# A change to a kernel

A Trainium2 kernel in Tile for eight cores. Each change is traced through the code before it is run; then its result is given, and at the end why.

## The inputs

From the reference program:

~~~python
D_MODEL = 1024
BATCH = 1
SEQ = 1024
DEPTH = 2
CHUNK = 64
N_META = 16
EPS = 1e-6
GLA_HEADS = 4
GLA_DV = D_MODEL // 2 // GLA_HEADS
GLA_DK = GLA_DV // 2
GLA_LOWRANK = 16
GLA_TAU = 16.0
FOX_DH = 64
FOX_HEADS = D_MODEL // 2 // FOX_DH
Q_BLOCK = 128
FORGET_BIAS_INIT = 4.0
D_FF = 128 * (-(-8 * D_MODEL // (3 * 128)))
CONV_W = 3
GLA_WIDTH = GLA_HEADS * GLA_DV
FOX_WIDTH = FOX_HEADS * FOX_DH
MIX_WIDTH = GLA_WIDTH + FOX_WIDTH
IN_SIZES = (GLA_HEADS * GLA_DK, GLA_HEADS * GLA_DK, GLA_WIDTH, GLA_WIDTH, GLA_LOWRANK,
            FOX_WIDTH, FOX_WIDTH, FOX_WIDTH, FOX_HEADS)
N_IN = sum(IN_SIZES)
kernel_name = "hymba_style_gla_fox_convffn_streaming"
_drawn_inputs = setup_float32
def setup_float32(seed: int = 0) -> dict:
    key = jax.random.key(0)
    ks = jax.random.split(key, 16)
    def nrm(k, shape, scale):
        return jax.random.normal(k, shape, jnp.float32) * scale
    return {
        'x': nrm(ks[0], (BATCH, SEQ, D_MODEL), 1.0),
        'meta_tokens': nrm(ks[1], (N_META, D_MODEL), 1.0),
        'attn_norm': 1.0 + nrm(ks[2], (DEPTH, D_MODEL), 0.02),
        'w_in': nrm(ks[3], (DEPTH, D_MODEL, N_IN), D_MODEL ** -0.5),
        'w_alpha_up': nrm(ks[4], (DEPTH, GLA_LOWRANK, GLA_HEADS * GLA_DK), GLA_LOWRANK ** -0.5),
        'b_alpha': nrm(ks[5], (DEPTH, GLA_HEADS * GLA_DK), 0.1),
        'b_forget': FORGET_BIAS_INIT + nrm(ks[6], (DEPTH, FOX_HEADS), 0.5),
        'gla_norm': 1.0 + nrm(ks[7], (DEPTH, GLA_WIDTH), 0.02),
        'fox_norm': 1.0 + nrm(ks[8], (DEPTH, FOX_WIDTH), 0.02),
        'w_out': nrm(ks[9], (DEPTH, MIX_WIDTH, D_MODEL), MIX_WIDTH ** -0.5),
        'ffn_norm': 1.0 + nrm(ks[10], (DEPTH, D_MODEL), 0.02),
        'w_up': nrm(ks[11], (DEPTH, D_MODEL, 2 * D_FF), D_MODEL ** -0.5),
        'conv_w': nrm(ks[12], (DEPTH, CONV_W, 2 * D_FF), CONV_W ** -0.5),
        'conv_b': nrm(ks[13], (DEPTH, 2 * D_FF), 0.02),
        'w_down': nrm(ks[14], (DEPTH, D_FF, D_MODEL), D_FF ** -0.5),
        'final_norm': 1.0 + nrm(ks[15], (D_MODEL,), 0.02),
    }
def setup_float32(seed=0):
    import zlib
    import numpy as np
    out = dict(_drawn_inputs(seed))
    spreads = {}
    factors = {'gla_norm': 5.837,
     'fox_norm': 3.224,
     'ffn_norm': 3.241,
     'conv_b': 3.03,
     'final_norm': 2.872}
    for name, (base, spread) in spreads.items():
        noise = np.random.default_rng([zlib.crc32(name.encode()), seed]).standard_normal(out[name].shape)
        drawn = base * np.exp(spread * noise) if base else spread * noise
        out[name] = __import__('jax').numpy.asarray(drawn.astype(out[name].dtype))
    for name, factor in factors.items():
        out[name] = (out[name] * factor).astype(out[name].dtype)
    return out
def setup_inputs():
    return {k: jnp.asarray(v).astype(jnp.bfloat16) for k, v in setup_float32(0).items()}
~~~

## The kernel

This version passes the check below. Parts that the changes do not touch are left out, as marked.

~~~python
import numpy as np
import ml_dtypes
import concourse.bass as bass
import concourse.tile as tile
from concourse import mybir
from concourse.kernels.custom_comms.operand import get_peer_info
from concourse.libnrt import PhysicalAddress, logical_to_physical_core_id
F32 = mybir.dt.float32
BF = mybir.dt.bfloat16
ACT = mybir.ActivationFunctionType
ALU = mybir.AluOpType
AX = mybir.AxisListType
D = 1024
FF = 2816
EPS = 1e-6
NEG = -1e30
META, HALO, OWN, T = 0, 16, 20, 148
GQ, GK, GV, GR, GL, FQ, FK, FV, FG = 0, 256, 512, 1024, 1536, 1552, 2064, 2576, 3088
RING = 22
def input_shard_spec():
    return {"fox_norm": (None, ("core_a", "core_b", "hbm"))}
def _consts():
# ... lines 23 to 35 left out
    c[66, 896:1024] = -1.0
    return c.astype(ml_dtypes.bfloat16)
def _consts32():
    c = np.zeros((8, 128, 328), np.float32)
    for r in range(8):
# ... lines 41 to 53 left out
        c[r, :, 312:328] = k2
    return c
def _turns():
    c = np.zeros((8, 128, 236), np.float32)
    for r in range(8):
        turn = (np.arange(22) + 2 * (11 * r // 8)) % 22
        for at, n, groups in ((0, 126, (16, 38, 104)), (126, 110, range(0, 110, 22))):
            src = np.arange(n)
            for g in groups:
                src[g:g + 22] = g + turn
            c[r, src, at + np.arange(n)] = 1
    return c.astype(ml_dtypes.bfloat16)
class K:
    pass
def kernel(tc, ins, outs):
    nc = tc.nc
    V, S, P, PE = nc.vector, nc.scalar, nc.gpsimd, nc.tensor
    out = outs[0]
    pid = nc.sync.partition_id()
    LNEXP, SILU = "natural_log_exp_and_others", "silu_and_others"
    def after(inst, on, why):
        tc.add_manual_dep(getattr(inst, "ins", inst), getattr(on, "ins", on).name,
                          mybir.DependencyInfo(mybir.DependencyClass.Sync, mybir.DependencyReason.DATA), reason=why)
# ... lines 77 to 82 left out
    with ExitStack() as es:
        cst = es.enter_context(tc.sbuf_pool(name="cst", bufs=1))
        wp = es.enter_context(tc.sbuf_pool(name="wp", bufs=RING))
        rot = es.enter_context(tc.sbuf_pool(name="rot", bufs=3))
        ps = es.enter_context(tc.psum_pool(name="ps", bufs=3))
        psv = es.enter_context(tc.psum_pool(name="psv", bufs=2))
        pacc = es.enter_context(tc.psum_pool(name="pacc", bufs=1))
        def pt(shape, dt=F32):
            return ps.tile(shape, dt, tag="ps", name="ps")
        def pd(shape, dt=F32):
            return psv.tile(shape, dt, tag="psv", name="psv")
        def warm(n, bank=None, src=None):
            bank = pt([128, 512]) if bank is None else bank
            src = cb if src is None else src
            for _ in range(n):
                PE.matmul(bank[:, 0:384], src[:, 0:128], src[:, 0:384], start=True, stop=True)
        def ring():
            return wp.tile([128, 2048], BF, tag="w", name="w")
# ... lines 101 to 103 left out
        def queued(d):
            if len(loads) >= 3:
                after(d, loads[-3], "loads in flight")
            if holds:
                after(d, holds.pop(), "the exchange first")
            loads.append(d)
        def wload_in(i, name, c0):
            t = ring()
            w = t[:].rearrange("p (k c) -> p k c", k=8)
            d = nc.sync.dma_start(out=w, in_=ins[name][i, :, bass.ds(c0, 256)].rearrange("(k p) c -> p k c", p=128))
            queued(d)
            return w
        def wload_rows(i, name, r0):
            t = ring()
            w = t[:].rearrange("p (k c) -> p k c", k=2)
            queued(nc.sync.dma_start(out=w, in_=ins[name][i, bass.ds(r0, 256), :].rearrange("(k p) c -> p k c", p=128)))
            return w
        cb = cst.tile([128, 1152], BF, name="cb")
        xo = ring()[:, 0:1024]
        xm = ring()[0:20, 0:1024]
        rows = [cst.tile([128, 128], BF, tag=f"rows{j}", name="rows") for j in range(4)]
        c32 = cst.tile([128, 328], F32, name="c32t")
        wsm = cst.tile([128, 16, 24], BF, name="wsm")
        wa = cst.tile([16, 2, 256], BF, name="wa")
        bfo = cst.tile([128, 16], BF, name="bfo")
        fg = cst.tile([64, 2], BF, name="fg")
        fgf = cst.tile([64, 2], F32, name="fgf")
        vt = cst.tile([128, 396], F32, name="vt")
        turns = cst.tile([128, 236], BF, name="turns")
# ... lines 133 to 137 left out
        nc.scalar.dma_start(out=xm[0:16, :], in_=ins["meta_tokens"][:, :])
        def vrows(eng, j, at, src, n):
            eng.dma_start(out=rows[j][at:at + n, :], in_=src)
        def vec2(name):
            return ins[name].rearrange("i (b p) -> (i b) p", p=128)
        vrows(nc.scalar, 0, 0, vec2("attn_norm"), 16)
        nc.scalar.dma_start(out=wsm[:, 0:8, 0:16], in_=ins["w_in"][0, :, GL:GL + 16].rearrange("(k p) c -> p k c", p=128))
# ... lines 145 to 165 left out
        h = cst.tile([128, 8, T], F32, name="h")
        xn = cst.tile([128, 8, T], BF, name="xn")
        va = cst.tile([128, 9, 128], BF, name="va")
        pm = cst.tile([128, 528], BF, name="pm")
        mt = cst.tile([128, 8, 9], F32, name="mt")
        nmm = cst.tile([128, 1], BF, name="nmm")
        zt = cst.tile([128, 312], F32, name="zt")
        yg = cst.tile([128, 4, T], BF, name="yg")
        ee = cst.tile([128, 2, T], F32, name="ee")
        epsb = cst.tile([128, 1], F32, name="epsb")
        s1 = cst.tile([67, 8, 3, T], BF, name="s1")
        s2 = cst.tile([64, 8, T], BF, name="s2")
        ytok = cst.tile([128, 1024], BF, name="ytok")
        finrow = cst.tile([128, 1024], BF, name="finrow")
        V.memset(pm[:], 0.0)
        V.memset(epsb[:], EPS)
        V.memset(s1[64:67, :, 0:2, :], 0.0)
        V.memset(nmm[:], 0.0)
        dummy = cst.tile([1, 2], F32, name="dummy")
# ... lines 185 to 197 left out
        P.tensor_scalar(out=s1[64:67, :, 0, :], in0=s1[64:67, :, 0, :], scalar1=0.0, scalar2=c32[64:67, 13:14], op0=ALU.mult, op1=ALU.add)
        P.memset(mt[:], NEG)
        P.tensor_copy(out=fgf[:], in_=fg[:])
        P.memset(va[:, :, 64:128], 1.0)
        P.memset(va[:, 8, 0:64], 0.0)
        def columns(parts):
            p = pd([128, 396])
            runs = []
            for j, a, z, c in parts:
                by = turns[0:126, 0:126] if j == 1 else turns[0:110, 126:236] if j == 2 else cb[a:z, a:z]
                PE.matmul(p[:, c:c + z - a], rows[j][a:z, :], by, start=True, stop=True)
                if runs and runs[-1][1] == c:
                    runs[-1][1] = c + z - a
                else:
                    runs.append([c, c + z - a])
            for c, z in runs:
                V.tensor_copy(out=vt[:, c:z], in_=p[:, c:z])
        def cwcol(i, j, b):
            c = (i * 3 + j) * 44 + b
            c = 158 + c if c < 110 else 136 + c - 110 if c < 132 else 268 + c - 132 if c < 260 else 28 + c - 260
            return vt[:, c:c + 1]
        vec = []
        for i in range(2):
# ... lines 221 to 226 left out
        bufs = []
        for i in range(2):
            b = K()
            b.flat = cst.tile([128, 4096], BF, tag=f"r1_{i}", name="r1")
# ... lines 231 to 233 left out
            b.g = cst.tile([128, 8, 130], F32, tag=f"g_{i}", name="g")
            b.r2 = cst.tile([128, 8, T], BF, tag=f"r2_{i}", name="r2")
            bufs.append(b)
        warm(19, src=pm)
        xh = [xo, xm]
        sq0 = rot.tile([128, 8, T], BF, tag="sq", name="sq", bufs=1)[:].rearrange("p a b -> p (a b)")
        ss0 = cst.tile([128, 8], F32, name="ss0")
        dia = cst.tile([128, 4, 128], BF, name="dia")
        V.memset(ss0[:], 1.0)
        for j, n in ((0, 128), (1, 20)):
            S.activation(out=sq0[0:n, 0:512], in_=xh[j][0:n, 0:512], func=ACT.Square, accum_out=ss0[0:n, 2 * j:2 * j + 1])
            V.tensor_tensor_reduce(out=sq0[0:n, 512:1024], in0=xh[j][0:n, 512:1024], in1=xh[j][0:n, 512:1024], scale=1.0, scalar=0.0,
                                   op0=ALU.mult, op1=ALU.add, accum_out=ss0[0:n, 2 * j + 1:2 * j + 2])
        V.tensor_tensor(out=ss0[:, 4:6], in0=ss0[:, 0:4:2], in1=ss0[:, 1:4:2], op=ALU.add)
        act(out=ss0[:, 6:8], in_=ss0[:, 4:6], func=ACT.Ln, scale=1.0 / 1024, bias=epsb[:, 0:1])
        act(out=ss0[:, 6:8], in_=ss0[:, 6:8], func=ACT.Exp, scale=-0.5)
        columns([(0, 0, 16, 0)])
        warm(3, src=pm)
        for j, n in ((0, 128), (1, 20)):
            V.tensor_scalar(out=dia[0:n, 2 * j, 0:n], in0=ident[0:n, 0:n], scalar1=ss0[0:n, 6 + j:7 + j], scalar2=None, op0=ALU.mult)
# ... lines 254 to 256 left out
        px = [pt([128, 2, 128]), pd([128, 2, 128])] + [pacc.tile([128, 512], F32, tag=f"acc{a}", name="acc")[:, 0:256].rearrange("p (a b) -> p a b", a=2)
                                                       for a in range(2)]
        pm20 = pd([128, 8, 20])
        for k in range(8):
            for z in range(2):
# ... lines 262 to 266 left out
        hal = cst.tile([128, 8, 4], F32, name="hal")
        V.tensor_tensor(out=xn[:, :, META:HALO], in0=pm20[:, :, 0:16], in1=gb0.to_broadcast([128, 8, 16]), op=ALU.mult)
        V.tensor_scalar(out=hal[:], in0=pm20[:, :, 16:20], scalar1=m1, scalar2=None, op0=ALU.mult)
        V.scalar_tensor_tensor(out=hal[:], in0=pm20[:, :, 12:16], scalar=m0, in1=hal[:], op0=ALU.mult, op1=ALU.add)
        V.tensor_tensor(out=xn[:, :, HALO:OWN], in0=hal[:], in1=gb0.to_broadcast([128, 8, 4]), op=ALU.mult)
# ... lines 272 to 275 left out
        def residual_in():
            pr, pm_ = pt([128, 8, 128], BF), pd([128, 8, 20], BF)
            for k in range(8):
                PE.transpose(pr[:, k, :], xo[:, k * 128:(k + 1) * 128], ident)
            for k in range(8):
                PE.transpose(pm_[:, k, :], xm[:, k * 128:(k + 1) * 128], cb[0:20, 0:20])
            V.tensor_copy(out=h[:, :, META:HALO], in_=pm_[:, :, 0:16])
            V.tensor_scalar(out=h[:, :, HALO:OWN], in0=pm_[:, :, 16:20], scalar1=m1, scalar2=None, op0=ALU.mult)
            V.scalar_tensor_tensor(out=h[:, :, HALO:OWN], in0=h[:, :, HALO - 4:HALO], scalar=m0,
                                   in1=h[:, :, HALO:OWN], op0=ALU.mult, op1=ALU.add)
            S.activation(out=h[:, :, OWN:T], in_=pr[:], func=ACT.Copy)
        ORDER = (3, 0, 4, 5, 1, 6, 7, 2)
        def rms(gain, c0=0, c1=T, between=None):
            n = c1 - c0
            sq = rot.tile([128, 8, T], BF, tag="sq", name="sq", bufs=1)
            hg = rot.tile([128, 4, T], F32, tag="sg", name="sg", bufs=1)
            for a, b in ((0, 3), (3, 6), (6, 8)):
                S.activation(out=sq[:, a:b, c0:c1], in_=h[:, a:b, c0:c1], func=ACT.Square)
            for k in range(3):
                P.tensor_scalar(out=hg[:, k, 0:n], in0=h[:, k, c0:c1], scalar1=gain[:, k:k + 1], scalar2=None, op0=ALU.mult)
            warm(7)
            pv = pt([128, T])
            for k in range(8):
                PE.matmul(pv[:, 0:n], o1024, sq[:, k, c0:c1], start=k == 0, stop=k == 7)
            warm(5) if between is None else between()
            rs = rot.tile([128, T], F32, tag="rs", name="rs", bufs=2)
            act(out=rs[:, 0:n], in_=pv[:, 0:n], func=ACT.Ln, bias=epsb[:, 0:1])
            act(out=rs[:, 0:n], in_=rs[:, 0:n], func=ACT.Exp, scale=-0.5)
            for k in ORDER:
                if k < 3:
                    P.tensor_tensor(out=xn[:, k, c0:c1], in0=hg[:, k, 0:n], in1=rs[:, 0:n], op=ALU.mult)
                else:
                    V.scalar_tensor_tensor(out=xn[:, k, c0:c1], in0=h[:, k, c0:c1], scalar=gain[:, k:k + 1],
                                           in1=rs[:, 0:n], op0=ALU.mult, op1=ALU.mult)
        def proj(w, bi, pool=pt):
            p = pool([128, T])
            for k in range(8):
                PE.matmul(p[:], w[:, k, bi * 128:(bi + 1) * 128], xn[:, k, :], start=k == 0, stop=k == 7)
            return p
        def layer(i, cc):
            v, b = vec[i], bufs[i]
            last = i == 1
            if i == 1:
                rms(v.attn)
            wk, wq_, wv_ = (wk_first if i == 0 and c0 == FK else [wload_in(i, "w_in", c0 + half * 256) for half in range(2)]
                            for c0 in (FK, FQ, FV))
            wgk = wload_in(i, "w_in", GK)
            wgv = [wload_in(i, "w_in", GV)]
            wgv.append(wload_in(i, "w_in", GV + 256))
            if i == 1:
                wgq = wload_in(i, "w_in", GQ)
                wr = [wload_in(i, "w_in", GR + half * 256) for half in range(2)]
            pl, pb0, pb1 = pt([128, T]), pt([128, T]), pd([128, T])
            for z, k in enumerate(ORDER if i == 1 else range(8)):
                PE.matmul(pb0[:], wk[0][:, k, 0:128], xn[:, k, :], start=z == 0, stop=z == 7)
# ... lines 331 to 333 left out
            glr = rot.tile([16, T], BF, tag="glr", name="glr", bufs=1)
            ez = rot.tile([128, 312], F32, tag="ez", name="ez", bufs=1)
            ls = rot.tile([128, 312], F32, tag="ls", name="ls", bufs=1)
            nlf = rot.tile([128, 16], BF, tag="nlf", name="nlf", bufs=1)
            bc = rot.tile([128, 2, T], F32, tag="bc", name="bc", bufs=1)
            ex = rot.tile([128, 2, T], F32, tag="ex", name="ex", bufs=1)
            dec = rot.tile([128, 2, 2], F32, tag="dec", name="dec", bufs=1)
            bend = bc[:, :, OWN:T].rearrange("p a (c t) -> p a c t", c=2)[:, :, :, 63]
            def logsig(c0, c1):
                S.activation(out=ez[:, c0:c1], in_=zt[:, c0:c1], func=ACT.Abs)
                act(out=ez[:, c0:c1], in_=ez[:, c0:c1], func=ACT.Exp, scale=-1.0)
                act(out=ez[:, c0:c1], in_=ez[:, c0:c1], func=ACT.Ln, bias=1.0)
                V.scalar_tensor_tensor(out=ls[:, c0:c1], in0=zt[:, c0:c1], scalar=0.0, in1=ez[:, c0:c1], op0=ALU.min, op1=ALU.subtract)
            def forget():
                pf = pd([128, 16])
                for k in range(8):
                    PE.matmul(pf[:, 0:8], xn[:, k, OWN:T], v.wsm[:, k, 16:24], start=k == 0, stop=k == 7)
                for k in range(8):
                    PE.matmul(pf[:, 8:16], xn[:, k, 0:128], v.wsm[:, k, 16:24], start=k == 0, stop=k == 7)
                V.tensor_tensor(out=zt[:, 2 * T:].rearrange("p (a b) -> p a b", a=2), in0=pf[:].rearrange("p (a b) -> p a b", a=2),
                                in1=v.bfo.unsqueeze(1).to_broadcast([128, 2, 8]), op=ALU.add)
            def forget_done():
                logsig(2 * T, 2 * T + 16)
                V.tensor_scalar(out=nlf[:], in0=ls[:, 2 * T:2 * T + 16], scalar1=-1.0, scalar2=None, op0=ALU.mult)
            def alpha():
                pa = pd([128, 2, T])
                for bb in range(2):
                    PE.matmul(pa[:, bb, :], v.wa[:, bb * 128:(bb + 1) * 128], glr[:], start=True, stop=True)
                for bb in range(2):
                    V.tensor_scalar(out=zt[:, bb * T:(bb + 1) * T], in0=pa[:, bb, :], scalar1=v.ba[:, bb:bb + 1], scalar2=None, op0=ALU.add)
            def crows(src, tri, n, c1, e0, nh):
                pc = pt([128, nh, n])
                for e in range(nh):
                    PE.matmul(pc[:, e, :], src[:, e0 + e:e0 + e + 1].to_broadcast([128, 128]), tri, start=True, stop=True)
                hi = rot.tile([67, 512], BF, tag="chi", name="chi", bufs=2)
                hv = hi[64:67, 0:nh * n].rearrange("p (a b) -> p a b", a=nh)
                S.activation(out=hv, in_=pc[64:67, :, :], func=ACT.Identity, scale=c32[64:67, 10:11], bias=c32[64:67, 11:12])
                V.scalar_tensor_tensor(out=s1[64:67, e0:e0 + nh, 1, c1:c1 + n], in0=pc[64:67, :, :], scalar=c32[64:67, 12:13],
                                       in1=hv, op0=ALU.mult, op1=ALU.add)
            c2 = 2 * T
            def logs(step):
                if step == 0:
                    S.activation(out=ez[:, 0:c2], in_=zt[:, 0:c2], func=ACT.Abs)
                    act(out=ez[:, 0:c2], in_=ez[:, 0:c2], func=ACT.Exp, scale=-1.0)
                else:
                    act(out=ez[:, 0:c2], in_=ez[:, 0:c2], func=ACT.Ln, bias=1.0)
            def decays(step=0):
                if step == 0:
                    V.scalar_tensor_tensor(out=ls[:, 0:c2], in0=zt[:, 0:c2], scalar=0.0, in1=ez[:, 0:c2], op0=ALU.min, op1=ALU.subtract)
                    scan()
                else:
                    chunk_ends()
            def scan():
                V.tensor_tensor_scan(out=bc[:].rearrange("p a b -> p (a b)"), data0=keep, data1=ls[:, 0:2 * T], initial=0.0,
                                     op0=ALU.mult, op1=ALU.add)
            def chunk_ends():
                if i == 0:
                    V.memset(ee[:, :, HALO:OWN], 0.0)
                for bb in range(2):
                    ch = bc[:, bb, OWN:T].rearrange("p (c t) -> p c t", c=2)
                    V.tensor_tensor(out=ee[:, bb, OWN:T].rearrange("p (c t) -> p c t", c=2),
                                    in0=ch[:, :, 63:64].to_broadcast([128, 2, 64]), in1=ch, op=ALU.subtract)
                V.tensor_tensor(out=ee[:, :, 0:16], in0=bc[:, :, 15:16].to_broadcast([128, 2, 16]), in1=bc[:, :, 0:16], op=ALU.subtract)
                act(out=ex[:], in_=ee[:], func=ACT.Exp, scale=1.0 / 16)
                act(out=dec[:], in_=bend, func=ACT.Exp, scale=1.0 / 16)
            c2 = 2 * T
            def low():
                S.activation(out=glr[:], in_=pl[0:16, :], func=ACT.Copy)
                if i == 0:
                    columns([(0, 0, 28, 0)])
# ... lines 404 to 408 left out
            for t, ws in ((1, wk), (0, wq_), (2, wv_)):
                for half in range(2):
                    for bi in range(2):
                        p = (pb0, pb1)[ne] if ne < 2 else proj(ws[half], bi, (pt, pd)[ne % 2])
                        for e in range(2):
                            d = half * 4 + bi * 2 + e
# ... lines 415 to 425 left out
            if i == 0:
                wgq = wload_in(i, "w_in", GQ)
                wr = [wload_in(i, "w_in", GR + half * 256) for half in range(2)]
            kp = rot.tile([128, 2, T], BF, tag="kp", name="kp", bufs=1)
            gv = rot.tile([128, 4, T], BF, tag="gv", name="gv", bufs=1)
            def gk_block(bb):
                p = proj(wgk, bb, pd)
                V.tensor_tensor(out=kp[:, bb, :], in0=p[:], in1=ex[:, bb, :], op=ALU.mult)
            def gv_block(hd):
                p = proj(wgv[hd // 2], hd % 2)
                S.activation(out=gv[:, hd, :], in_=p[:], func=ACT.Copy)
            gv_block(0)
            gv_block(1)
# ... lines 439 to 442 left out
            kv = rot.tile([128, 6, 128], BF, tag="kv", name="kv", bufs=1)
            kvm = rot.tile([16, 6, 128], BF, tag="kvm", name="kvm", bufs=1)
            gq = rot.tile([128, 2, T], BF, tag="gq", name="gq", bufs=1)
            sg = rot.tile([128, 4, T], F32, tag="sg", name="sg", bufs=1)
            gc = rot.tile([128, 4, T], F32, tag="gc", name="gc", bufs=1)
            u = rot.tile([128, 3, 2, 128], F32, tag="u", name="u", bufs=1)
            def turn_kv():
                pk = pt([128, 6, 128], BF)
                pkm = pt([128, 6, 128], BF)
                for j in range(6):
                    src = kp[:, j, :] if j < 2 else gv[:, j - 2, :]
                    PE.transpose(pk[:, j, :], src[:, OWN:T], ident)
                for j in range(6):
                    src = kp[:, j, :] if j < 2 else gv[:, j - 2, :]
                    PE.transpose(pkm[:, j, :], src[:, 0:128], ident)
                S.activation(out=kv[:], in_=pk[:], func=ACT.Copy)
                S.activation(out=kvm[:], in_=pkm[0:16], func=ACT.Copy)
            def gq_block(bb):
                p = proj(wgq, bb)
                S.activation(out=gq[:, bb, :], in_=p[:], func=ACT.Copy, scale=0.125)
            def gr_block(hd, now=True):
                p = proj(wr[hd // 2], hd % 2, pd)
                def take():
                    V.tensor_copy(out=gc[:, hd, :], in_=p[:])
                return take() if now else take
            def updates():
                pu = pt([128, 4, 128]), idle[:, 0:256].rearrange("p (a b) -> p a b", a=2)
                for j in (0, 2, 1):
                    for hd in range(4):
                        bb, q = hd // 2, (hd % 2) * 64
                        src = kvm[0:16] if j == 2 else kv[j * 64:(j + 1) * 64]
                        dst = pu[1][q:q + 64, bb, :] if j == 1 else pu[0][q:q + 64, j + bb, :]
                        PE.matmul(dst, src[:, bb, q:q + 64], src[:, 2 + hd, :], start=True, stop=True)
                S.activation(out=u[:, 0:2].rearrange("p a b c -> p (a b) c"), in_=pu[0][:], func=ACT.Copy)
                S.activation(out=u[:, 2], in_=pu[1], func=ACT.Copy)
            def send_updates():
                gs = rot.tile([128, 130], F32, tag="gs", name="gs", bufs=2)
                for bb in range(2):
                    V.scalar_tensor_tensor(out=gs[:, bb * 64:(bb + 1) * 64].bitcast(BF), in0=u[:, 0, bb, :], scalar=dec[:, bb, 1:2],
                                           in1=u[:, 2, bb, :], op0=ALU.mult, op1=ALU.add)
                V.tensor_tensor(out=gs[:, 128:130], in0=bend[:, :, 0], in1=bend[:, :, 1], op=ALU.add)
                inc = cc.remote_dma_broadcast_einops(b.g[:], gs[:], remote_sem=cc.sems[i * 3 + 1], repeat="R p c -> S p R c")
                cc.wait_inc(cc.sems[i * 3 + 1], inc, acquire=[b.g[:]])
                gates.append(P.memset(dummy[:, i:i + 1], 0.0))
            r1 = b.all
            km = r1[:, 0, 1, 0:16]
            GRP = ((0, 3), (3, 6), (6, 8))
            tot = rot.tile([128, 9], F32, tag="tot", name="tot", bufs=1)
            offs = rot.tile([128, 9], F32, tag="offs", name="offs", bufs=1)
            nms = {}
            def offsets():
                po = pd([128, 9])
                PE.matmul(po[:, 0:1], sel[:, :], r1[:, 0, 1, 15:16], start=True, stop=True)
                PE.matmul(po[:, 1:9], sel[:, :], r1[:, :, 1, T - 1], start=True, stop=True)
                V.tensor_copy(out=tot[:], in_=po[:])
                V.tensor_tensor_scan(out=offs[:], data0=tot[:], data1=tot[:], initial=0.0, op0=ALU.add, op1=ALU.bypass)
            def metamax():
                pmt = pd([128, 9, 16])
                for q in range(8):
                    PE.matmul(pmt[:, q, :], r1[:, q, 0, OWN:T], km, start=True, stop=True)
                PE.matmul(pmt[:, 8, :], r1[:, 0, 0, 0:128], km, start=True, stop=False)
                PE.matmul(pmt[:, 8, :], ident, mqk[:, 0:16], start=False, stop=True)
                V.tensor_reduce(out=mt[:, :, 8:9], in_=pmt[:, 0:8, :], axis=AX.X, op=ALU.max)
                V.tensor_reduce(out=nmm[0:16, :], in_=pmt[0:16, 8, :], axis=AX.X, op=ALU.max, negate=True)
            def rowmax(q, starts=(0, 4)):
                lq = r1[:, q, 0, OWN:T]
                for j0 in starts:
                    if j0 > q:
                        break
                    j1 = min(j0 + 4, q + 1)
                    p = pd([128, 4, 128])
                    jd = j1 - 1 if j1 == q + 1 else j1
                    if jd > j0:
                        PE.matmul(p[:, 0:jd - j0, :], lq, r1[:, j0:jd, 1, OWN:T], start=True, stop=True)
                    if jd < j1:
                        PE.matmul(p[:, jd - j0, :], lq, r1[:, q, 1, OWN:T], start=True, stop=False)
                        PE.matmul(p[:, jd - j0, :], ident, mqk, start=False, stop=True)
                    V.tensor_reduce(out=mt[:, q, j0:j1].unsqueeze(2), in_=p[:, 0:j1 - j0, :], axis=AX.X, op=ALU.max)
            def groupmax(g):
                q0, q1 = GRP[g]
                nq = q1 - q0
                V.tensor_tensor(out=mt[:, q0:q1, 0:8], in0=mt[:, q0:q1, 0:8],
                                in1=offs[:, 0:8].unsqueeze(1).to_broadcast([128, nq, 8]), op=ALU.add)
                nms[g] = rot.tile([128, 4], BF, tag="nm", name="nm", bufs=2)
                V.tensor_reduce(out=nms[g][:, 0:nq].unsqueeze(2), in_=mt[:, q0:q1, :], axis=AX.X, op=ALU.max, negate=True)
            def maxrows(g):
                q0, q1 = GRP[g]
                pr = pt([128, 4, 128])
                for q in range(q1 - q0):
                    PE.matmul(pr[:, q, :], nms[g][:, q:q + 1].to_broadcast([128, 128]), ident, start=True, stop=True)
                if g == 0:
                    PE.matmul(pr[:, 3, 0:16], nmm[:, 0:1].to_broadcast([128, 128]), cb[:, 0:16], start=True, stop=True)
                S.activation(out=r1[64:65, q0:q1, 0, OWN:T], in_=pr[64:65, 0:q1 - q0], func=ACT.Copy)
                if g == 0:
                    S.activation(out=r1[64:65, 0, 0, 0:16], in_=pr[64:65, 3, 0:16], func=ACT.Copy)
            def attend(g, pv):
                q0, q1 = GRP[g]
                nq = q1 - q0
                n = nq * 128
                todo = []
                def pv_step():
                    lhs, a, rhs, j = todo.pop(0)
                    PE.matmul(pv[:, a * 128:n], lhs, rhs, start=j < 0, stop=j == q1 - 1)
                for j in range(-1, q1):
                    a = max(0, j - q0)
                    p = pt([128, 4, 128])
                    pf_ = p[:].rearrange("p a b -> p (a b)")
                    lk = r1[:, 0, 1, 0:128] if j < 0 else r1[:, j, 1, OWN:T]
                    if j >= q0:
                        PE.matmul(p[:, a, :], lk, r1[:, j, 0, OWN:T], start=True, stop=False)
                        PE.matmul(p[:, a, :], ident, mkq, start=False, stop=True)
                        if a + 1 < nq:
                            PE.matmul(p[:, a + 1:nq, :], lk, r1[:, j + 1:q1, 0, OWN:T], start=True, stop=True)
                    else:
                        PE.matmul(p[:, 0:nq], lk, r1[:, q0:q1, 0, OWN:T], start=True, stop=True)
                    if j < 0:
                        m = n
                        if g == 0:
                            m = n + 16
                            PE.matmul(p[:, 3, 0:16], lk, r1[:, 0, 0, 0:16], start=True, stop=False)
                            PE.matmul(p[:, 3, 0:16], ident, mkq[:, 0:16], start=False, stop=True)
                        act(out=pm[0:16, 0:m], in_=pf_[0:16, 0:m], func=ACT.Exp)
                        if g == 0:
                            PE.matmul(pv[:, n:m], va[:, 8, :], pm[:, n:m], start=True, stop=True)
                        todo.append((va[:, 8, :], 0, pm[:, 0:n], j))
                    else:
                        e = rot.tile([128, 384], BF, tag="pe", name="pe", bufs=4)
                        act(out=e[:, a * 128:n], in_=pf_[:, a * 128:n], func=ACT.Exp, bias=offs[:, j:j + 1])
                        todo.append((va[:, j, :], a, e[:, a * 128:n], j))
                    if len(todo) > 2:
                        pv_step()
                    yield
                while todo:
                    pv_step()
                yield
            def vacc(a):
                return pacc.tile([128, 512], F32, tag=f"acc{a}", name="acc")
            sqs, frs = {}, {}
            def fsquare(g, pv, n):
                sqs[g] = rot.tile([128, 400], BF, tag="fsq", name="fsq", bufs=2)
                if g == 2:
                    S.activation(out=sqs[g][:, 0:n], in_=pv[:, 0:n], func=ACT.Square)
                else:
                    tmp = rot.tile([128, 400], BF, tag="ftm", name="ftm", bufs=1)
                    V.tensor_copy(out=tmp[:, 0:n], in_=pv[:, 0:n])
                    V.tensor_tensor(out=sqs[g][:, 0:n], in0=tmp[:, 0:n], in1=tmp[:, 0:n], op=ALU.mult)
            def frstd(g, n):
                pn = pt([128, 512])
                PE.matmul(pn[:, 0:n], wnorm, sqs[g][:, 0:n], start=True, stop=True)
                frs[g] = rot.tile([64, 400], F32, tag="fr", name="fr", bufs=2)
                act(out=frs[g][:, 0:n], in_=pn[0:64, 0:n], func=ACT.Ln)
                act(out=frs[g][:, 0:n], in_=frs[g][:, 0:n], func=ACT.Exp, scale=-0.5)
            def fscale(g, pv):
                q0, q1 = GRP[g]
                n = (q1 - q0) * 128
                V.scalar_tensor_tensor(out=s2[:, q0:q1, OWN:T], in0=pv[0:64, 0:n].rearrange("p (a b) -> p a b", b=128), scalar=v.fox,
                                       in1=frs[g][:, 0:n].rearrange("p (a b) -> p a b", b=128), op0=ALU.mult, op1=ALU.mult)
                q1 = min(q1, 7)
                V.tensor_copy(out=s2[:, q0 + 1:q1 + 1, HALO:OWN], in_=s2[:, q0:q1, T - 4:T])
                if g == 0:
                    V.scalar_tensor_tensor(out=s2[:, 0, 0:16], in0=pv[0:64, n:n + 16], scalar=v.fox, in1=frs[g][:, n:n + 16],
                                           op0=ALU.mult, op1=ALU.mult)
                    V.tensor_copy(out=s2[:, 1:8, 0:16], in_=s2[:, 0:1, 0:16].to_broadcast([64, 7, 16]))
                    V.tensor_copy(out=s2[:, 0, HALO:OWN], in_=s2[:, 0, HALO - 4:HALO])
            su = rot.tile([128, 9, 2, 128], BF, tag="su", name="su", bufs=1)
            wl = rot.tile([128, 2, 9], F32, tag="wl", name="wl", bufs=1)
            G = b.g
            def prefix_weights():
                ld = G[:, :, 128:130].rearrange("p s b -> p b s")
                lm = rot.tile([128, 2, 8], F32, tag="lm", name="lm", bufs=1)
                V.tensor_tensor(out=lm[:], in0=ld, in1=mlt.unsqueeze(1).to_broadcast([128, 2, 8]), op=ALU.mult)
                cs = rot.tile([128, 2, 8], F32, tag="cs", name="cs", bufs=1)
                V.tensor_tensor_scan(out=cs[:].rearrange("p a b -> p (a b)"), data0=keep8, data1=lm[:].rearrange("p a b -> p (a b)"),
                                     initial=0.0, op0=ALU.mult, op1=ALU.add)
                V.tensor_tensor(out=wl[:, :, 0:8], in0=cs[:, :, 7:8].to_broadcast([128, 2, 8]), in1=cs[:], op=ALU.subtract)
                V.tensor_copy(out=wl[:, :, 8:9], in_=cs[:, :, 7:8])
                act(out=wl[:], in_=wl[:], func=ACT.Exp, scale=1.0 / 16)
            def prefix_terms():
                V.tensor_tensor(out=wl[:, :, 0:8], in0=wl[:, :, 0:8], in1=mlt.unsqueeze(1).to_broadcast([128, 2, 8]), op=ALU.mult)
                gu = G[:, :, 0:128].bitcast(BF).rearrange("p s (b v) -> p s b v", b=2)
                wu_ = wl[:, :, 0:8].rearrange("p b s -> p s b").unsqueeze(3)
                for eng, s0, s1_ in ((P, 5, 8), (V, 0, 5)):
                    eng.tensor_tensor(out=su[:, s0:s1_], in0=gu[:, s0:s1_], in1=wu_[:, s0:s1_].to_broadcast([128, s1_ - s0, 2, 128]), op=ALU.mult)
                P.tensor_tensor(out=su[:, 8], in0=u[:, 1], in1=wl[:, :, 8:9].to_broadcast([128, 2, 128]), op=ALU.mult)
            st = [rot.tile([128, 2, 128], BF, tag=f"st{j}", name="st", bufs=1) for j in range(4)]
            def prefix_sum():
                p0 = pd([128, 2, 128])
                for s in range(9):
                    PE.matmul(p0[:].rearrange("p a b -> p (a b)"), ident, su[:, s].rearrange("p a b -> p (a b)"), start=s == 0, stop=s == 8)
                return p0
            def states(p0):
                for bb in range(2):
                    V.scalar_tensor_tensor(out=st[1][:, bb, :], in0=p0[:, bb, :], scalar=dec[:, bb, 0:1], in1=u[:, 0, bb, :],
                                           op0=ALU.mult, op1=ALU.add)
                for bb in range(2):
                    V.scalar_tensor_tensor(out=st[2][:, bb, :], in0=st[1][:, bb, :], scalar=dec[:, bb, 1:2], in1=u[:, 2, bb, :],
                                           op0=ALU.mult, op1=ALU.add)
                V.tensor_copy(out=st[0][:], in_=p0[:])
            obs = []
            def outputs():
                for par in range(2):
                    q = par * 64
                    po = pd([128, 2, T])
                    for bb in range(2):
                        for j, (a, z) in ((0, (16, 20)), (1, (20, 84)), (2, (84, 148)), (3, (0, 16))):
                            PE.matmul(po[:, bb, a:z], st[j][q:q + 64, bb, :], gq[q:q + 64, bb, a:z], start=True, stop=True)
                    ob = rot.tile([128, 2, T], BF, tag="gob", name="gob", bufs=2)
                    V.tensor_copy(out=ob[:], in_=po[:])
                    sq = rot.tile([128, 2, T], BF, tag="gsq", name="gsq", bufs=2)
                    V.tensor_tensor(out=sq[:], in0=ob[:], in1=ob[:], op=ALU.mult)
                    obs.append((ob, sq))
            def out_norms():
                pns, ogs, grs = [], [], []
                for ob, sq in obs:
                    pn = pt([128, 2, T])
                    PE.matmul(pn[:].rearrange("p a b -> p (a b)"), o128, sq[:].rearrange("p a b -> p (a b)"), start=True, stop=True)
                    pns.append(pn)
                for par in range(2):
                    gr = rot.tile([128, 2, T], F32, tag="grs", name="grs", bufs=2)
                    act(out=gr[:], in_=pns[par][:], func=ACT.Ln, bias=epsb[:, 0:1])
                    grs.append(gr)
                for par in range(2):
                    og = rot.tile([128, 2, T], F32, tag="og", name="og", bufs=2)
                    for bb in range(2):
                        hd = bb * 2 + par
                        V.scalar_tensor_tensor(out=og[:, bb, :], in0=obs[par][0][:, bb, :], scalar=v.gla[:, hd:hd + 1], in1=gc[:, hd, :],
                                               op0=ALU.mult, op1=ALU.mult)
                    ogs.append(og)
                sig(1, 0)
                sig(1, 1)
                for par in range(2):
                    gr = grs[par]
                    V.scalar_tensor_tensor(out=gr[:], in0=gr[:], scalar=0.5, in1=sg[:, par::2, :], op0=ALU.mult, op1=ALU.add)
                    act(out=gr[:], in_=gr[:], func=ACT.Exp, scale=-1.0)
                V.tensor_copy(out=b.r2[64:128, 0::2, :], in_=b.r2[0:64, 1::2, :])
                for par in range(2):
                    V.tensor_tensor(out=yg[:, par::2, :], in0=ogs[par][:], in1=grs[par][:], op=ALU.mult)
            def sig(j, step):
                g_, o = gc[:, 2 * j:2 * j + 2], sg[:, 2 * j:2 * j + 2]
                if step == 0:
                    act(out=o, in_=g_, func=ACT.Exp, scale=-1.0)
                else:
                    act(out=o, in_=o, func=ACT.Ln, bias=1.0)
            pv0, pv1, idle = vacc(0), vacc(1), vacc(2)
            a0, a1 = attend(0, pv0), attend(1, pv1)
            turn_kv()
            offsets()
# ... lines 690 to 692 left out
            groupmax(0)
            pvt = pt([128, 9, 64], BF)
            for r in range(8):
                PE.transpose(pvt[:, r, :], r1[0:64, r, 2, OWN:T], cb[0:64, 0:64])
            PE.transpose(pvt[:, 8, :], r1[0:64, 0, 2, 0:128], cb[0:64, 0:64])
            S.activation(out=va[:, 0:8, 0:64], in_=pvt[:, 0:8, :], func=ACT.Copy)
            S.activation(out=va[0:16, 8, 0:64], in_=pvt[0:16, 8, :], func=ACT.Copy)
            rowmax(3)
            maxrows(0)
# ... lines 702 to 730 left out
            gq_block(1)
            next(a1)
            pv2 = vacc(2)
            a2 = attend(2, pv2)
            next(a2)
            V.tensor_copy(out=st[3][:], in_=u[:, 1])
            fscale(0, pv0)
            next(a2)
            fsquare(1, pv1, 384)
            next(a2)
            prefix_terms()
            gr_block(0)
            next(a2)
            gr_block(1)
            next(a2)
            frstd(1, 384)
            next(a2)
            next(a2)
            p0 = prefix_sum()
            next(a2)
            fscale(1, pv1)
            next(a2)
            states(p0)
            next(a2)
            fsquare(2, pv2, 256)
            outputs()
            sig(0, 0)
            frstd(2, 256)
            late = [gr_block(2, False), gr_block(3, False)]
            fscale(2, pv2)
            inc = cc.remote_dma_broadcast_einops(b.r2[0:64], s2[:], remote_sem=cc.sems[i * 3 + 2], rearrange="R p S c -> S p R c")
            cc.wait_inc(cc.sems[i * 3 + 2], inc, acquire=[b.r2[:]])
            gates.append(P.memset(dummy[:, i:i + 1], 0.0))
            sig(0, 1)
            for f in late:
                f()
            out_norms()
            if i == 0:
                residual_in()
                columns([(0, 0, 32, 0), (1, 0, 126, 32), (2, 0, 110, 158), (3, 0, 128, 268)])
            warm(12 if last else 6)
            c0, c1 = (HALO + 2, T) if last else (0, T)
            n = c1 - c0
            wo = [wload_rows(i, "w_out", r * 256) for r in range(4)]
            def accs():
                return [pacc.tile([128, 512], F32, tag=f"acc{a}", name="acc")[:, 0:3 * T].rearrange("p (a b) -> p a b", a=3) for a in range(3)]
            def residual(acc, z=0):
                for a in range(3):
                    k1 = min(3, 8 - a * 3)
                    V.tensor_tensor(out=h[:, a * 3:a * 3 + k1, c0 + z:c1], in0=h[:, a * 3:a * 3 + k1, c0 + z:c1],
                                    in1=acc[a][:, 0:k1, z:n], op=ALU.add)
            acc = accs()
            for kb in range(4):
                for ob in range(8):
                    PE.matmul(acc[ob // 3][:, ob % 3, 0:n], wo[2 + kb // 2][:, kb % 2, ob * 128:(ob + 1) * 128], b.r2[:, kb * 2, c0:c1],
                              start=kb == 0 and ob % 3 == 0, stop=False)
            for a in range(3):
                for kb in (0, 2, 1, 3):
                    for ob in range(a * 3, min(a * 3 + 3, 8)):
                        PE.matmul(acc[a][:, ob % 3, 0:n], wo[kb // 2][:, kb % 2, ob * 128:(ob + 1) * 128], yg[:, kb, c0:c1],
                                  start=False, stop=kb == 3 and ob in (2, 5, 7))
            residual(acc)
            def resid_hi():
                warm(8)
                V.tensor_copy(out=hi, in_=h[:, :, OWN:T])
                for k in range(8):
                    PE.matmul(acc[k // 4][:, (k % 4) * 128:(k % 4 + 1) * 128], hi[:, k, :], ident, start=k % 4 == 0, stop=False)
            def resid_lo():
                for k in range(8):
                    PE.matmul(acc[k // 4][:, (k % 4) * 128:(k % 4 + 1) * 128], lo[:, k, :], ident, start=False, stop=False)
            if last:
                hl = bufs[0].g[:].rearrange("p a b -> p (a b)").bitcast(BF)[:, 0:2048].rearrange("p (z a b) -> p z a b", z=2, a=8)
                hi, lo = hl[:, 0], hl[:, 1]
                acc = [pacc.tile([128, 512], F32, tag=f"acc{a}", name="acc") for a in range(2)]
# ... lines 805 to 810 left out
            pend = []
            pmeta = pd([128, 8, 16])
            def cols(kb):
                return 16 if not last and kb > 3 else 0
            def send_meta():
                part = rot.tile([128, 130], F32, tag="gs", name="gs", bufs=2)
                V.tensor_copy(out=part[:, 0:128], in_=pmeta[:].rearrange("p a b -> p (a b)"))
                G = bufs[1].g
                V.memset(part[:, 128:130], 0.0)
                inc = cc.remote_dma_broadcast_einops(G[:], part[:], remote_sem=cc.sems[10], repeat="R p c -> S p R c")
                cc.wait_inc(cc.sems[10], inc, acquire=[G[:]])
                for w in (4, 2, 1):
                    P.tensor_tensor(out=G[:, 0:w, 0:128], in0=G[:, 0:w, 0:128], in1=G[:, w:2 * w, 0:128], op=ALU.add)
                P.tensor_tensor(out=h[:, :, 0:16], in0=h[:, :, 0:16], in1=G[:, 0, 0:128].rearrange("p (a b) -> p a b", a=8), op=ALU.add)
            def down(kb, wd, bi, a_t, part=(0, 1)):
                if last:
                    for z in part:
                        PE.matmul(acc[z][:], a_t[:, 2:n], wd[:, bi, z * 512:(z + 1) * 512], start=False, stop=kb == 21)
                    return
                for ob in range(8):
                    PE.matmul(acc[ob // 3][:, ob % 3, 16:n], wd[:, bi, ob * 128:(ob + 1) * 128], a_t[:, 16:n],
                              start=kb == 0 and ob % 3 == 0, stop=kb == 21 and ob in (2, 5, 7))
                if kb < 4:
                    for ob in range(8):
                        PE.matmul(pmeta[:, ob, :], wd[:, bi, ob * 128:(ob + 1) * 128], a_t[:, 0:16],
                                  start=kb == 0 and ob == 0, stop=kb == 3 and ob == 7)
                if kb == 3:
                    send_meta()
            conv = []
            def glu(kb, wd, bi, ys, eng=V):
                gsl = rot.tile([128, T], F32, tag="gsl", name="gsl", bufs=2)
                z = cols(kb)
                act(out=gsl[:, z:n], in_=ys[1][:, z:n], func=ACT.Silu)
                at = rot.tile([128, T], BF, tag="at", name="at", bufs=5)
                eng.tensor_tensor(out=at[:, z:n], in0=ys[0][:, z:n], in1=gsl[:, z:n], op=ALU.mult)
                if not last and kb in (2, 3):
                    V.tensor_scalar(out=at[:, 0:16], in0=at[:, 0:16], scalar1=c32[:, 14:15], scalar2=None, op0=ALU.mult)
                pend.append((kb, wd, bi, at))
            for c in range(11):
# ... lines 850 to 855 left out
                if c == 0:
                    ups = [pt([128, 2, T]) for _ in range(2)]
                    for j, k in enumerate(ORDER):
                        for bi in range(2):
                            for z, w in enumerate((wu, wg)):
                                PE.matmul(ups[bi][:, z, 0:n], w[:, k, bi * 128:(bi + 1) * 128], xn[:, k, c0:c1],
                                          start=j == 0 and z == 0, stop=j == 7 and z == 1)
                for bi in range(2):
                    kb = c * 2 + bi
# ... lines 865 to 867 left out
                    else:
                        p = pt([128, 2, T])
                        for z, w in enumerate((wu, wg)):
                            for k in range(8):
                                PE.matmul(p[:, z, z0:n], w[:, k, bi * 128:(bi + 1) * 128], xn[:, k, c0 + z0:c1], start=k == 0, stop=k == 7)
                    if last and kb == 2:
                        resid_lo()
                    if len(pend) >= 2 and kb < 20:
                        down(*pend.pop(0))
                    ys = {}
                    for z in (1, 0):
                        fb = z * 22 + kb
                        y = rot.tile([128, T], F32, tag=f"y{z}", name="y", bufs=3)
                        S.activation(out=y[:, z0:n], in_=p[:, z, z0:n], func=ACT.Identity, scale=v.cw(2, fb), bias=v.cb[:, fb:fb + 1])
                        ys[z] = y
                    if kb == 21:
                        glu(*conv.pop(0), eng=P)
                    for tap in (1, 0):
                        for z in (1, 0):
# ... lines 887 to 890 left out
                    if len(conv) > 1:
                        glu(*conv.pop(0), eng=P if kb == 20 else V)
            glu(*conv.pop(0))
            S.preload_act_table_set(LNEXP)
            if last:
                for a in pend[:-1]:
                    down(*a)
                for z in range(2):
                    down(*pend[-1], part=(z,))
                return acc
            for a in pend:
                down(*a)
            residual(acc, 16)
        shared = [x for b in bufs for x in (b.flat[:], b.g[:], b.r2[:])]
        with tc.collective(replica_groups=[list(range(8))], shared_outs=shared, sems=11) as cc:
# ... lines 906 to 908 left out
            fsq = rot.tile([128, 8, T], BF, tag="sq", name="sq", bufs=1)
            ss = rot.tile([128, 4], F32, tag="ss", name="ss", bufs=1)
            for z in range(2):
                S.activation(out=fsq[:, z * 4:z * 4 + 4, 0:128], in_=acc[z][:].rearrange("p (a b) -> p a b", a=4),
                             func=ACT.Square, accum_out=ss[:, z:z + 1])
                if z == 0:
                    V.tensor_scalar(out=ss[:, 2:3], in0=ss[:, 0:1], scalar1=1.0 / 1024, scalar2=EPS, op0=ALU.mult, op1=ALU.add)
# ... lines 916 to 942 left out
~~~

## The check

Each version is built for the chip and then run in the instruction-level simulator with its race detector on. The run must end, and the outputs must be finite and agree with the reference within bounds. A version can fail by a data race, a semaphore race, a deadlock, NaN or inf, wrong values, a read of memory that it has not written, or a refusal by the build. The simulator fills memory that was never written with NaN and refuses most reads of bytes that still belong to an earlier tile. Tile gives a tile its slot at its first write; tiles of one tag take their slots in the order in which the code first writes them, while other ready work may be reordered; a deadlock over slots is found when the kernel is built. The race detector takes semaphore waits and drains, with what follows from them, as order. Queue order serves between TensorE's matmuls and transposes, except in the row-tile case below; on another engine it does not order a compute instruction's write after an earlier compute instruction's read, whatever the distance. It also counts as data races, when nothing orders them, two engines on one PSUM bank and 32-partition quadrant, reads included; two matmuls from different row tiles of one tiling mode into one bank and quadrant; and two Pool instructions in which different Q7 cores both read or both write the same 16 partitions, the cores being counted from each operand's start partition. A wait on an engine's compute instruction covers its earlier compute instructions. Most reads of SBUF or PSUM bytes last written under another tensor's name are refused, padding included.

## Change 1, to the kernel above

~~~diff
--- before.py
+++ after.py
@@ -542,6 +542,8 @@
                 todo = []
                 def pv_step():
                     lhs, a, rhs, j = todo.pop(0)
+                    if j < 0 and g == 0:
+                        PE.matmul(pv[:, n:n + 16], va[:, 8, :], pm[:, n:n + 16], start=True, stop=True)
                     PE.matmul(pv[:, a * 128:n], lhs, rhs, start=j < 0, stop=j == q1 - 1)
                 for j in range(-1, q1):
                     a = max(0, j - q0)
@@ -562,8 +564,6 @@
                             PE.matmul(p[:, 3, 0:16], lk, r1[:, 0, 0, 0:16], start=True, stop=False)
                             PE.matmul(p[:, 3, 0:16], ident, mkq[:, 0:16], start=False, stop=True)
                         act(out=pm[0:16, 0:m], in_=pf_[0:16, 0:m], func=ACT.Exp)
-                        if g == 0:
-                            PE.matmul(pv[:, n:m], va[:, 8, :], pm[:, n:m], start=True, stop=True)
                         todo.append((va[:, 8, :], 0, pm[:, 0:n], j))
                     else:
                         e = rot.tile([128, 384], BF, tag="pe", name="pe", bufs=4)
@@ -621,15 +621,13 @@
                 V.tensor_tensor(out=wl[:, :, 0:8], in0=wl[:, :, 0:8], in1=mlt.unsqueeze(1).to_broadcast([128, 2, 8]), op=ALU.mult)
                 gu = G[:, :, 0:128].bitcast(BF).rearrange("p s (b v) -> p s b v", b=2)
                 wu_ = wl[:, :, 0:8].rearrange("p b s -> p s b").unsqueeze(3)
-                for eng, s0, s1_ in ((P, 5, 8), (V, 0, 5)):
+                for eng, s0, s1_ in ((P, 6, 8), (V, 0, 6)):
                     eng.tensor_tensor(out=su[:, s0:s1_], in0=gu[:, s0:s1_], in1=wu_[:, s0:s1_].to_broadcast([128, s1_ - s0, 2, 128]), op=ALU.mult)
                 P.tensor_tensor(out=su[:, 8], in0=u[:, 1], in1=wl[:, :, 8:9].to_broadcast([128, 2, 128]), op=ALU.mult)
             st = [rot.tile([128, 2, 128], BF, tag=f"st{j}", name="st", bufs=1) for j in range(4)]
-            def prefix_sum():
-                p0 = pd([128, 2, 128])
-                for s in range(9):
+            def prefix_sum(p0, s0):
+                for s in range(s0, s0 + 3):
                     PE.matmul(p0[:].rearrange("p a b -> p (a b)"), ident, su[:, s].rearrange("p a b -> p (a b)"), start=s == 0, stop=s == 8)
-                return p0
             def states(p0):
                 for bb in range(2):
                     V.scalar_tensor_tensor(out=st[1][:, bb, :], in0=p0[:, bb, :], scalar=dec[:, bb, 0:1], in1=u[:, 0, bb, :],
@@ -649,7 +647,7 @@
                     ob = rot.tile([128, 2, T], BF, tag="gob", name="gob", bufs=2)
                     V.tensor_copy(out=ob[:], in_=po[:])
                     sq = rot.tile([128, 2, T], BF, tag="gsq", name="gsq", bufs=2)
-                    V.tensor_tensor(out=sq[:], in0=ob[:], in1=ob[:], op=ALU.mult)
+                    S.activation(out=sq[:], in_=po[:], func=ACT.Square)
                     obs.append((ob, sq))
             def out_norms():
                 pns, ogs, grs = [], [], []
@@ -746,18 +744,21 @@
             frstd(1, 384)
             next(a2)
             next(a2)
-            p0 = prefix_sum()
+            fscale(1, pv1)
+            p0 = pd([128, 2, 128])
+            prefix_sum(p0, 0)
             next(a2)
-            fscale(1, pv1)
+            prefix_sum(p0, 3)
             next(a2)
-            states(p0)
+            prefix_sum(p0, 6)
             next(a2)
             fsquare(2, pv2, 256)
-            outputs()
+            states(p0)
             sig(0, 0)
             frstd(2, 256)
             late = [gr_block(2, False), gr_block(3, False)]
             fscale(2, pv2)
+            outputs()
             inc = cc.remote_dma_broadcast_einops(b.r2[0:64], s2[:], remote_sem=cc.sems[i * 3 + 2], rearrange="R p S c -> S p R c")
             cc.wait_inc(cc.sems[i * 3 + 2], inc, acquire=[b.r2[:]])
             gates.append(P.memset(dummy[:, i:i + 1], 0.0))
~~~

### Trace

1. Hunks in order.
 (a) `pv_step` gains a matmul for `j < 0 and g == 0` into `pv[:, n:n + 16]`, from `va[:, 8, :]` and `pm[:, n:n + 16]`.
 (b) The matching matmul right after the `pm` exp is removed.
 (c) The split of `su` becomes Pool 6:8 and Vector 0:6.
 (d) `prefix_sum` takes `p0` and a start and runs three terms.
 (e) The square in `outputs` moves to ScalarE and reads `po` in PSUM (tag psv) instead of `ob`.
 (f) `fscale(1, pv1)` moves one `next(a2)` earlier, `p0` is allocated by the caller, and `states(p0)` moves behind `fsquare(2)`. `outputs()` moves behind `late` and `fscale(2)`, before the exchange.

2. Hunks a and b, the trips of `attend(0, pv0)`. GRP[0] = (0, 3), so n = 384, and j runs -1, 0, 1, 2. At j=-1 the exp writes `pm[0:16, 0:400]`, and todo has length 1. At j=0 it is 2. At j=1 it is 3, so `pv_step` pops the j=-1 entry: first the new matmul into columns 384:400, then the main one into 0:384 with start. The rest follow after j=2 or in the final while loop. The new slice n:n+16 equals the old n:m, since m = n + 16.

3. Is `pm` still intact when the delayed read comes? `pm` is a single cst tile shared by all groups. Group 1 has n = m = 384 and writes `pm[0:16, 0:384]`; group 2 has n = 256. Neither touches 384:400. The next writer of those columns is group 0 of layer 1, traced after this read, so Tile orders it. Rows 16:128 come from `V.memset(pm[:], 0.0)`. The interleaving in the omitted lines cannot alter this column argument.

4. Do the has_written bits hurt? The meta matmul has start=True and overwrites 384:400. The next matmul has start=True on 0:384; by the Trainium skill's page on PSUM, first_mm clears bits over the whole bank and quadrants, not data. Nothing later accumulates on 384:400: the subsequent ones write `pv[:, a * 128:n]`. So `pv[0:64, n:n + 16]` keeps its value for `fsquare`/`fscale(0)`. This is the same relative order as before; 400 fp32 fit one bank. Both are TensorE with K=128, so no row tiles differ.

5. Hunk c. Pool writes su[:, 6:8] and then su[:, 8]; Vector writes su[:, 0:6]. Indices 0..8 are covered once each. The two Pool instructions use all 128 partitions from partition 0, so each Q7 core keeps its own 16. The broadcasts take `s1_ - s0` = 2 and 6, matching. SBUF operands only.

6. Hunk d. Calls with 0, 3, 6 give s = 0,1,2 / 3,4,5 / 6,7,8. start only at s=0, stop only at s=8. Between them, `next(a2)` writes `pt` tiles and pv2 (acc2), in different banks from p0's psv slot, so no clear reaches p0's bits. Does any `pd` come between the first part and `states(p0)`? `attend` uses `pt`, `fsquare(2)` none. So nothing else asks for a psv slot between p0's first part and `states(p0)`.

7. Count of `next(a2)`: j from -1 to 7 gives nine yields and one final yield, ten. The new text: one after `attend(2, pv2)`, one after fscale(0), one after fsquare(1), one after gr_block(0), one after gr_block(1), two after frstd(1), three around the prefix parts: ten. The generator is drained before `fsquare(2, pv2, 256)` and does not run out.

8. `fscale(1, pv1)` earlier: it needs `frs[1]`, made by `frstd(1, 384)` above it, and a complete pv1, already read by `fsquare(1)`. It writes s2[:, 3:6] and HALO columns of 4:7. Its value is unchanged.

9. Hunk e. `V.tensor_copy(out=ob[:], in_=po[:])` and `S.activation(out=sq[:], in_=po[:], func=ACT.Square)` both read one bank from two engines. Could they collide? Both name the same tile, and Tile serializes any same-bank pair of two engines within a tensor, so a semaphore sits between them. The operand is legal: ScalarE reads fp32 PSUM and writes bf16 to SBUF. Square is a plain filler function; it is already used by `rms` and `fsquare(2)` among Ln and Exp. The value differs only in that the square is taken before the bf16 rounding of `ob`; that is a small change in a mean of 128 squares.

10. Hunk f, slots of psv (2 buffers). The new order of tiles is p0, late2, late3, po(par 0), po(par 1). p0 is released by `states(p0)`, traced before late. Then late2 and late3 hold both slots, and their readers, `take()`, are traced after the exchange, while `outputs()` is traced before. Does po(0) wait on something that waits on po(0)?

11. po(0) needs late2's release, which needs late2's eight matmuls and the copy `V.tensor_copy(out=gc[:, hd, :], in_=p[:])`. That copy depends on the projection, which needs `wr` and `xn`, and on gc. Columns gc[:, 2] and gc[:, 3] have earlier readers only in a previous layer. It does not depend on st, ob, sq or the wait on `cc.sems[i * 3 + 2]`. The data and slot edges run late matmul, take, release, po, ob copy, with no data edge back.

12. But on Vector, `take` stands later in the code than the `ob` copies. Does that make a cycle by queue order? By the check's description, tiles of one tag take their slots in the order of first writes, while other ready work may be reordered. The `ob` copy is not ready, as its producer has no slot, whereas `take` is ready, so it can be issued first. The same holds for take of late3 and po(1). The exchange reads s2 from `fscale(2)`, and its wait and the `P.memset` gate are on neither Vector's copies nor TensorE. What `wait_inc` does inside is not printed; its arguments name only b.r2. This stays the risk of the change.

13. Would the exchange across cores deadlock? Each core's send needs s2 complete: `fscale(2)`, from frstd(2) and pv2, with `pt` and pacc tiles only. It does not wait for po.

14. Inputs of the moved `outputs()`: st[0..2] from `states(p0)`, st[3] from `V.tensor_copy(out=st[3][:], in_=u[:, 1])`, gq from gq_block. All are written earlier in code. `obs` is filled before `out_norms()`. Tags gob and gsq have two buffers for two tiles. The columns 16:20, 20:84, 84:148, 0:16 cover all 148 before the reads. par 0 uses row tile 0:64 and par 1 row tile 64:128, each in its own psv bank; reuse of a bank waits on the previous tile's readers, including the new ScalarE read.

15. Weighing: the meta matmul reads columns that no one else overwrites, the accumulation keeps its single start, and the two readers of `po` are serialized. The riskiest new access is the first write of po(0) while both late tiles are held; it is closed by the independent `V.tensor_copy(out=gc[:, hd, :], in_=p[:])`, ready before it. The forecast is that the version passes, with a slot deadlock as the main doubt.

Verdict before the run: it passes the check (chance of passing: 77 in 100).

### Result

The version deadlocked.

~~~text
concourse.bass_interp.DeadlockException: Deadlock detected!
Tile psv_987 (needed by I-988, InstMatmult from kernel.py::646) is waiting for a slot of tag 'psv' (without tag= or offset=, a tile's tag is its name) of pool 'psv' (bufs=2); all of that tag's slots are held by psv_967, psv_976.
Tile w_1619 (needed by I-1620, InstDMACopy from kernel.py::113) is waiting for a slot of tag 'w' (without tag= or offset=, a tile's tag is its name) of pool 'wp' (bufs=22); all of that tag's slots are held by w_1077, w_1079, w_1081, w_1083, w_118, w_119, w_1202, w_1204, w_1206, w_1262, w_1264, w_1266, w_1343, w_1345, w_1347, w_1440, w_1442, w_1444, w_1537, w_1539, w_1541, w_1617.
If the tiles on a line above must be live at the same time, raise bufs= for their tag or give some of them another tag.
Core 0, ins I-989, InstMatmult from kernel.py::646 deadlocked waiting for instruction I-988, InstMatmult from kernel.py::646 to start in instruction I-989
Core 0, ins I-990, InstMatmult from kernel.py::646 deadlocked waiting for instruction I-989, InstMatmult from kernel.py::646 to start in instruction I-990
Core 0, ins I-992, InstMatmult from kernel.py::646 deadlocked waiting for instruction I-990, InstMatmult from kernels/tile_own_d
~~~

## Trying a fix

The message's first line says psv_987, first written by I-988 at line 646, the `po` matmul of `outputs`, finds both psv buffers held by psv_967 and psv_976. Counting back, the two instructions of `fscale(2, pv2)` precede 987, and each held tile is followed by eight matmuls: they are the two `late` projections. Their only readers, the `take` copies, stand after the `ob` copies in the code. Step 10 saw this; step 12 relied on `take` being moved ahead, which the run refutes, though the cut message names no edge that holds it. The second line, w_1619, likely follows: w_118 and w_119 appear to be `xo` and `xm`, read by `residual_in` behind this point. The moved `outputs()` set it off. Both takes must precede it; moving them keeps the new place of `outputs()`.

~~~diff
--- before.py
+++ after.py
@@ -759,4 +759,6 @@
             late = [gr_block(2, False), gr_block(3, False)]
             fscale(2, pv2)
+            for f in late:
+                f()
             outputs()
             inc = cc.remote_dma_broadcast_einops(b.r2[0:64], s2[:], remote_sem=cc.sems[i * 3 + 2], rearrange="R p S c -> S p R c")
@@ -764,6 +766,4 @@
             gates.append(P.memset(dummy[:, i:i + 1], 0.0))
             sig(0, 1)
-            for f in late:
-                f()
             out_norms()
             if i == 0:
~~~

Each late tile now has its last reader before the first `po` write, so the two `po` tiles take the two psv buffers in turn, and p0 is released by `states(p0)` before them. The takes need only projections, and `gc` columns 2 and 3 are read later, in `out_norms`. The ring wait should clear too. The remaining doubts are a fault hidden behind the deadlock, such as the ScalarE and Vector reads of `po`, and the rounding of the square; both look small. Chance of passing: 86 in 100.

The patched version passed the check.

The run confirms that reading both late tiles before `outputs()` clears the deadlock, the ring wait included; the patched version was not run on a chip. It cures the fault and keeps every hunk, none of them tested alone. It gives up only the deferral of the two `gc` copies past the exchange. "Both takes must precede it" is too strong: the message also allows more `bufs` or "another tag". By a count in written order, one take ahead of `outputs()` would also free a slot, which the two `po` tiles could use in turn; that was not run. Matching w_118 and w_119 to `xo` and `xm` stays a guess.

## Why change 1 failed

The rule, which the message states, is that a tile's first write waits while unreleased tiles hold all the slots of its tag. Before the change, `outputs()` stood ahead of `late`: both `po` tiles had their readers written before the late tiles asked for slots, and nothing asked for psv between `late` and its copies. No printed edge forbids hoisting the copies; that they were not hoisted rests on the message.

On a chip. The build stops while the instructions are being ordered, so no program exists and nothing reaches a chip.

The trace in hindsight. Step 12 went wrong, and step 15 rested on it. Step 10 had the exact picture. Step 12 then closed the question with "`take` is ready, so it can be issued first". The permission that ready work may be reordered was read as a promise that the builder would hoist two Vector copies past the slot request. Nothing printed guarantees that, and step 11's absence of a data edge back to `po` does not supply it either.

Step 12 also named the unprinted inside of `wait_inc` as the remaining risk, which was the wrong place to look: the call declares that the semaphore will gain a count, holds no engine, and makes later accesses of `b.r2` wait. The patched version leaves the call where it was and passes.

A plain count in written order showed the danger: two psv slots, two tiles unread, two more `po` tiles requested before `for f in late:`. Step 15 called this access closed while naming it the riskiest.

The deciding counts of steps 4, 6 and 7 hold.

To carry over. When a change puts tile requests between a tile's first write and its last reader, by moving either the requests or the reader, count that tag's live tiles in written order against `bufs`. Do not close a shortage on the hope that the builder will move the later reader ahead.
